# A change to a kernel

A Trainium2 kernel in raw Bass. Each change is traced through the code before it is run; then its result is given, and at the end why.

## The inputs

From the reference program:

~~~python
D_MODEL = 1024
BATCH = 1
SEQ = 1024
DEPTH = 1
CHUNK = 64
Q_BLOCK = 128
HEAD_DIM = 64
N_HEADS_A = 8
N_HEADS_B = 8
IDX_HEADS = 8
IDX_DIM = 64
TOPK_MAX = 256
ROPE_DIM = HEAD_DIM // 4
ROPE_THETA = 500000.0
N_GROUPS = 4
EXPERTS_PER_GROUP = 8
N_EXPERTS = N_GROUPS * EXPERTS_PER_GROUP
TOPK_IN_GROUP = 2
D_EXPERT = 512
EXPERT_BLOCK = 128
RMS_EPS = 1e-6
NEG_INF = -1e30
ATTN_SCALE = HEAD_DIM ** -0.5
IDX_SCALE = IDX_DIM ** -0.5
W_IN_SPLITS = (N_HEADS_A * HEAD_DIM, HEAD_DIM, HEAD_DIM, IDX_HEADS * IDX_DIM, IDX_DIM, IDX_HEADS,
               N_HEADS_B * HEAD_DIM, N_HEADS_B * HEAD_DIM, N_HEADS_B * HEAD_DIM, N_HEADS_B,
               D_MODEL, D_MODEL)
W_IN_COLS = sum(W_IN_SPLITS)
kernel_name = 'hybrid_dsa_fox_hiermoe_adaln_block'
_drawn_inputs = setup_inputs
def setup_inputs(seed: int = 0) -> dict:
    key = jax.random.key(seed)
    ks = jax.random.split(key, 24)
    L, D = DEPTH, D_MODEL
    def nrm(k, shape, scale):
        return jax.random.normal(k, shape, jnp.float32) * scale
    x = nrm(ks[0], (BATCH, SEQ, D), 1.0)
    c = nrm(ks[1], (BATCH, D), 1.0)
    start = jax.random.randint(ks[2], (BATCH, 1), 0, 64, dtype=jnp.int32) * CHUNK
    positions = (start + jnp.arange(SEQ, dtype=jnp.int32)[None, :]).astype(jnp.int32)
    return {
        'x': x,
        'c': c,
        'positions': positions,
        'w_mod': nrm(ks[3], (L, D, 6 * D), D ** -0.5),
        'b_mod': nrm(ks[4], (L, 6 * D), 0.02),
        'g_mix': 1.0 + nrm(ks[5], (L, D), 0.02),
        'w_in': nrm(ks[6], (L, D, W_IN_COLS), D ** -0.5),
        'b_forget': 2.0 + nrm(ks[7], (L, N_HEADS_B), 0.5),
        'w_out_a': nrm(ks[8], (L, N_HEADS_A * HEAD_DIM, D), (N_HEADS_A * HEAD_DIM) ** -0.5),
        'w_out_b': nrm(ks[9], (L, N_HEADS_B * HEAD_DIM, D), (N_HEADS_B * HEAD_DIM) ** -0.5),
        'w_out': nrm(ks[10], (L, D, D), D ** -0.5),
        'g_ffn': 1.0 + nrm(ks[11], (L, D), 0.02),
        'w_group': nrm(ks[12], (L, D, N_GROUPS), D ** -0.5),
        'b_group': nrm(ks[13], (L, N_GROUPS), 0.01),
        'w_router': nrm(ks[14], (L, D, N_EXPERTS), D ** -0.5),
        'b_router': nrm(ks[15], (L, N_EXPERTS), 0.01),
        'w_e_gate': nrm(ks[16], (L, N_EXPERTS, D, D_EXPERT), D ** -0.5),
        'w_e_up': nrm(ks[17], (L, N_EXPERTS, D, D_EXPERT), D ** -0.5),
        'w_e_down': nrm(ks[18], (L, N_EXPERTS, D_EXPERT, D), D_EXPERT ** -0.5),
        'g_final': 1.0 + nrm(ks[19], (D,), 0.02),
    }
def setup_inputs(seed=0):
    import zlib
    import numpy as np
    out = dict(_drawn_inputs(seed))
    spreads = {}
    factors = {'b_group': 6.754, 'b_router': 4.293, 'g_final': 2.839}
    for name, (base, spread) in spreads.items():
        noise = np.random.default_rng([zlib.crc32(name.encode()), seed]).standard_normal(out[name].shape)
        drawn = base * np.exp(spread * noise) if base else spread * noise
        out[name] = __import__('jax').numpy.asarray(drawn.astype(out[name].dtype))
    for name, factor in factors.items():
        out[name] = (out[name] * factor).astype(out[name].dtype)
    return out
~~~

## The kernel

This version passes the check below. Parts that the changes do not touch are left out, as marked.

~~~python
from contextlib import ExitStack
import numpy as np
import concourse.bass as bass
from concourse import mybir
F32 = mybir.dt.float32
F32R = mybir.dt.float32r
BF16 = mybir.dt.bfloat16
I32 = mybir.dt.int32
ALU = mybir.AluOpType
ACT = mybir.ActivationFunctionType
AX = mybir.AxisListType
ds = bass.ds
P = 128
D = 1024
S = 1024
KT = D // P
TT = S // P
HD = 64
NH = 8
PAIRS = NH // 2
# ... lines 21 to 31 left out
DQ = D // NT
# ... lines 33 to 40 left out
EPS = 1e-6
NEG = -1e30
U = 1024
# ... lines 44 to 53 left out
N_B, N_U = PAIRS * TT, 2 * PAIRS * TT
# ... lines 55 to 71 left out
        self.sem, self.n, self.i, self.per, self.n0 = sem, 0, None, 0, 0
    def up(self, ins, by=1):
# ... lines 74 to 84 left out
def build(nc, x, c, positions, w_mod, b_mod, g_mix, w_in, b_forget, w_out_a, w_out_b, w_out, g_ffn,
          w_group, b_group, w_router, b_router, w_e_gate, w_e_up, w_e_down, g_final, out):
    w_in_v = w_in[0].rearrange("(t p) n -> p t n", p=P)
    w_mod_v = w_mod[0].rearrange("(t p) n -> p t n", p=P)
    x_v = x[0].rearrange("(t p) d -> t p d", p=P)
    h2_d = nc.dram_tensor("h2_rows", (S, D), F32).ap()
    y_d = [nc.dram_tensor(f"sum_rows{z}", (S + P, D), F32).ap() for z in range(2)]
    h2_q = h2_d.rearrange("s (q d) -> (s q) d", q=NT)
    y_q = [y.rearrange("s (q d) -> (s q) d", q=NT) for y in y_d]
    cum_d = nc.dram_tensor("cum_rows", (NH, S), F32).ap()
    with ExitStack() as ctx:
        def sb(name, shape, dt=F32):
            return ctx.enter_context(nc.sbuf_tensor(name, shape, dt))
        def sem(name):
            return ctx.enter_context(nc.semaphore(name))
        ident = sb("ident", [P, P])
        upper = sb("upper", [P, P])
        ones = sb("ones", [P, P])
        small = sb("small", [P, 600])
        with nc.sbuf_tensor("arena", [P, 51 * U], F32) as arena:
            pass
        rounded = [sb(f"rounded{u}", [P, U], F32R) for u in range(51)]
        def at(u, n, shape=None):
            a = arena[:, int(u * U):int(u * U) + n]
            if shape is not None:
                names = " ".join(f"a{k}" for k in range(len(shape)))
                a = a.rearrange(f"p ({names}) -> p {names}", **{f"a{k}": s for k, s in enumerate(shape)})
            return a
        ps = ctx.enter_context(nc.psum_tensor("ps", [P, 8, 512], F32))
# ... lines 114 to 121 left out
        cT = sm(KT)
        sil = sm(KT)
        bmod = sm(16)
        gmix = sm(KT)
        a1 = sm(KT)
        sh1 = sm(KT)
        ssq = sm(TT)
        rstd = sm(TT)
        wi = sm(TT * NH, [TT, NH])
        thr_bits, cand, cnt, kneed, sigma, bitt = sm(NSB), sm(NSB), sm(NSB), sm(NSB), sm(NSB), sm(1)
        wm = sm(NSB)
        rs = sm(16)
# ... lines 134 to 142 stand in the diff
        kT = at(25, 2 * U, [2, S])
        va = at(20.5, 512, [TT, HD])
        relu = [at(30, U), at(31, U)]
        qtm = [at(32, 512, [NH, HD]), at(32.5, 512, [NH, HD])]
        ktm = [at(33, 256, [2, P]), at(33.5, 256, [2, P])]
        kraw = [at(35, P_N), at(35.21875, P_N)]
        rt = [at(34, 128 * 2, [2, NH, ROPE]), at(34.25, 128 * 2, [2, NH, ROPE])]
        rk = [at(34.5, 64, [2, 2, ROPE]), at(34.5 + 1 / 16, 64, [2, 2, ROPE])]
        fall = at(34.75, 64, [TT, NH])
        fe = at(34.75 + 1 / 16, 64, [TT, NH])
        fl = at(34.75 + 2 / 16, 64, [TT, NH])
        fx = at(34.75 + 3 / 16, 64, [TT, NH])
        late = used[0]
        cum = sm(64, [TT, NH])
        bfb = sm(8)
# ... lines 158 to 165 left out
        posi = sm(TT).bitcast(I32)
        cumT = at(36, U)
        sc = at(16, MTOT)
        bias = [[at(u, U) for u in s] for s in ((21, 22), (25, 29))]
        raw = [[at(u, U) for u in s] for s in ((23, 24), (27, 28))]
        vall = [at(u, U, [TT, P]) for u in (42, 12)]
        wB = [at(u, U, [KT, P]) for u in (11, 13, 41)]
        lg_b = [[at(u, U) for u in s] for s in ((30, 31), (32, 33), (34, 35), (36, 14))]
        lg_a = [[at(u, U) for u in s] for s in ((30, 31), (34, 34.5), (32, 33), (35, 35.5))]
# ... lines 175 to 177 left out
        oT = [[at(u, U) for u in (25, 27, 28, 29)], [at(37 + p, U) for p in range(PAIRS)]]
        junk = [at(49 + j / 2, 512).bitcast(BF16) for j in range(2)]
        eqt, pre, selt = at(11, U), at(13, U), at(42, U)
        nmax = sm(16)
        wqa = [at(8 + k / 2, 512) for k in range(6)] + [at(50, 512), at(50.5, 512)]
        atm = [at(41 + z / 2, 512, [NH, HD]) for z in range(2)]
        art = [at(15.5 + z / 4, 256, [2, NH, ROPE]) for z in range(2)]
        qaT = at(21, 4 * U, [4, S])
        bmb = at(8, 4 * U, [4, D])
        gffn = at(12, U)
        gt1, sh2, a2, gt2 = acc[2:6]
        wO = [[at(8 + 3 * z, U, [KT, P]), at(9 + 3 * z, U, [KT, P]), at(10 + 3 * z, 512, [4, P]), at(10.5 + 3 * z, 512, [4, P])]
              for z in range(2)]
        eg = [at(34 + z, U) for z in range(2)]
        mT = at(16, 8 * U, [KT, S])
        wout = at(26, 8 * U, [KT, D])
# ... lines 194 to 197 left out
        x1 = at(0, 8 * U, [TT, D])
        ytmp = [at(42 + z, U) for z in range(2)]
        sqj = at(44, 512).bitcast(BF16)
        h2 = [at(49 + z, U) for z in range(2)]
        h2T = [at(24 + z, U, [KT, P]) for z in range(2)]
        wgr = at(44.5, KT * (NG + NE), [KT, NG + NE])
        bgr = ones[:, 0:NG + NE]
        lgt = small[:, late:late + TT * (NG + NE)].rearrange("p (t e) -> p t e", t=TT)
        doff = [26 * U]
        def dsp(n, shape=None):
            a = at(doff[0] / U, n, shape)
# ... lines 209 to 230 left out
        assert doff[0] <= 33.5 * U, doff[0] / U
# ... lines 232 to 234 left out
        w_gu = [at(u, 8 * U, [2, KT, FE]) for u in (8, 16, 0)]
        w_dn = [at(u, 4 * U, [FE // P, D]) for u in (34, 38, 28)]
        xg = [at(42 + q * DQ / U, DQ) for q in range(AHEAD)]
# ... lines 238 to 245 left out
        idx_g = [ones[:, 40 + q:41 + q].bitcast(I32) for q in range(AHEAD)]
        idx_s = [ones[:, 48 + 2 * q:50 + 2 * q].bitcast(I32) for q in range(AHEAD)]
        yb = at(8, 8 * U, [TT, D])
        gfin = acc[2]
# ... lines 250 to 324 left out
        pt_copied = sem("pt_copied")
        pv_done = sem("pv_done")
        o_done = sem("o_done")
        wqa_in = sem("wqa_in")
        qa_ps = sem("qa_ps")
        qa_tm = sem("qa_tm")
        qa_rope = sem("qa_rope")
# ... lines 332 to 338 stand in the diff
        freq_ok = sem("freq_ok")
# ... lines 340 to 346 stand in the diff
        xn_ok = sem("xn_ok")
        acc_ok = sem("acc_ok")
        modp_ok = sem("modp_ok")
        mod1_ok = sem("mod1_ok")
        xt_ps = sem("xt_ps")
        xt_act = sem("xt_act")
        xt_dve = sem("xt_dve")
# ... lines 354 to 371 left out
        relu_ok = sem("relu_ok")
        score_ok = sem("score_ok")
        N_IU = NSB * NH
        def logits(n):
            return (lg_b if n < N_B else lg_a)[n % 4]
        def pT_of(n, g):
            return (pT_b if n < N_B else pT_a)[g % 4]
# ... lines 379 to 410 stand in the diff
                             w_in_v[:, kt:kt + 2, C_QA:C_QA + 512]).then_inc(wqa_in, 16)
            sp.wait_ge(cumt_sb, 1)
            sp.dma_start(cum_d, cumT[0:NH, :]).then_inc(cum_out, 16)
            sp.wait_ge(cum_out, 16)
            def bias_rows(p):
                for z in range(2):
                    sp.dma_start(bias[p % 2][z], cum_d[2 * p + z:2 * p + z + 1, :].to_broadcast([P, S])).then_inc(row_in[p % 2], 16)
# ... lines 418 to 424 left out
            for k in range(2):
                sp.dma_start(y_d[1].rearrange("(t q) (k n) -> q t k n", q=P, k=2)[:, :, k, :],
                             zeros.unsqueeze(1).to_broadcast([P, TT + 1, 512])).then_inc(zero_out, 16)
# ... lines 428 to 438 left out
            for q in range(4):
                sp.dma_start(bmb[:, q, :], b_mod[0:1, (2 + q) * D:(3 + q) * D].to_broadcast([P, D])).then_inc(bmb_in, 16)
            sp.dma_start(gffn, g_ffn[0:1, :].to_broadcast([P, D])).then_inc(bmb_in, 16)
# ... lines 442 to 462 left out
            sp.dma_start(wgr[:, :, 0:NG], w_group[0].rearrange("(t q) n -> q t n", q=P), allow_slow_non_contiguous=True).then_inc(r_in, 16)
            sp.dma_start(wgr[:, :, NG:NG + NE], w_router[0].rearrange("(t q) n -> q t n", q=P), allow_slow_non_contiguous=True).then_inc(r_in, 16)
            sp.dma_start(bgr[:, 0:NG], b_group[0:1, :].to_broadcast([P, NG])).then_inc(r_in, 16)
            sp.dma_start(bgr[:, NG:NG + NE], b_router[0:1, :].to_broadcast([P, NE])).then_inc(r_in, 16)
# ... lines 467 to 484 left out
            sp.dma_start(gfin, g_final.rearrange("(o n) -> o n", o=1).to_broadcast([P, D])).then_inc(gf_in, 16)
# ... lines 486 to 507 left out
                sp.dma_start(x1[:, t, :], y_d[0][t * P:(t + 1) * P, :]).then_inc(x_in[t], 16)
                sp.dma_start(yb[:, t, :], y_d[1][t * P:(t + 1) * P, :]).then_inc(x_in[t], 16)
            for t in range(TT):
                sp.wait_ge(f_ok, t + 1)
                sp.dma_start(out[0].rearrange("(t q) d -> t q d", q=P)[t], x1[:, t, :]).then_inc(out_ok, 16)
            sp.wait_ge(out_ok, 16 * TT)
        @block.gpsimd
        def _(pool):
# ... lines 516 to 521 stand in the diff
                pool.memset(wm[:, b:b + 1], float(WB[B0 + b] - TOPK + 1)).then_inc(freq_ok, 1)
            pool.memset(ident[:], 0.0).then_inc(pool_chain, 1)
            pool.memset(upper[:], 1.0).then_inc(pool_chain, 1)
            pool.memset(ones[:], 1.0).then_inc(consts, 1)
            chain.n = 2
            pool.wait_ge(pool_chain, 2)
            pool.affine_select(out=ident[:], in_=ident[:], compare_op=ALU.not_equal, fill=1.0, base=0,
                               pattern=[[-1, P]], channel_multiplier=1).then_inc(consts, 1)
            pool.affine_select(out=upper[:], in_=upper[:], compare_op=ALU.is_ge, fill=0.0, base=0,
                               pattern=[[1, P]], channel_multiplier=-1).then_inc(consts, 1)
            pool.wait_ge(c_in, 80)
            pool.wait_ge(consts, 3)
            for t in range(TT):
# ... lines 535 to 542 left out
                chain.up(pool.tensor_scalar(wi[:, t, :], kraw[t % 2][:, P_WI:P_WI + NH], float(np.float32(NH ** -0.5)), None, ALU.mult))
                pool.wait_ge(pool_chain, chain.now())
                pool.tensor_tensor(fall[:, t, :], kraw[t % 2][:, P_F:P_F + NH], bfb, ALU.add).then_inc(k_spread, 1)
# ... lines 546 to 550 left out
            for n in range(N_B):
# ... lines 552 to 556 left out
                for z in range(2):
                    diagonal = bias[p % 2][z][:, b * P:(b + 1) * P]
# ... lines 559 to 600 left out
                        scatter_rows(b + 2, (q + 2) % AHEAD)
                        pool.wait_ge(ye_ok, b + 2)
                        pool.wait_ge(idxs_ok, b + 1)
                        pool.sem_inc(stand, 1)
                        pool.indirect_dma_start(y_q[z], bass.IndirectOffsetOnAxis(idx_s[q][:, 0:1], 0), ye[z], None, compute_op=ALU.add).then_inc(y_out[z], 16)
                    pool.nop()
            for z in range(2):
                pool.wait_ge(y_out[z], (used + (1 - z)) // 2 * 16)
# ... lines 609 to 632 stand in the diff
                if t >= 2:
                    act.wait_ge(it_ps, t - 1)
                    act.wait_ge(rope_ok, t - 1)
                    act.wait_ge(k_spread, t - 1)
                act.activation(kraw[t % 2], ps[:, t % 2, 0:P_N], ACT.Copy).then_inc(q_copied, 1)
                act.activation(qtm[t % 2].rearrange("p h d -> p (h d)"), ps[:, 2 + t % 2, :], ACT.Copy).then_inc(q_copied, 1)
            def turned_out(t):
                act.wait_ge(it_ps, t + 1)
                act.activation(qiT[:, :, t * P:(t + 1) * P], ps[:, 4 + t % 2, :].rearrange("p (j m) -> p j m", j=4),
                               ACT.Copy).then_inc(it_copied, 1)
                act.activation(kT[:, :, t * P:(t + 1) * P], ps[:, 6 + t % 2, 0:2 * P].rearrange("p (j m) -> p j m", j=2),
                               ACT.Copy).then_inc(it_copied, 1)
# ... lines 645 to 650 left out
            act.activation(fl, fe, ACT.Exp, scale=-1.0).then_inc(f_exp, 1)
            act.wait_ge(f_exp, 1)
            act.activation(fe, fl, ACT.Ln, bias=1.0).then_inc(f_ln, 1)
            for n in range(N_IU):
                w = WB[B0 + n // NH]
                act.wait_ge(rel_ps, n + 1)
                if n >= 2:
                    act.wait_ge(score_ok, n - 1)
                b = 2 * (n % 4)
                act.activation(relu[n % 2][:, 0:w], ps[:, b:b + 2, :].rearrange("p a b -> p (a b)")[:, 0:w], ACT.Relu,
                               scale=float(HD ** -0.5)).then_inc(relu_ok, 1)
            def pj_evac(p, g):
                act.wait_ge(pj_ps, 6 * p + g + 1)
# ... lines 664 to 670 stand in the diff
                    dst = vall[p % 2][:, 4 * half:4 * half + 4, :].rearrange("q a n -> q (a n)")
                act.activation(dst, ps[:, 7, :], ACT.Copy, scale=float(HD ** -0.5) if j == 1 else 1.0).then_inc(pj_out, 1)
            def exps(n):
                b = UNITS[n][2]
                for z in range(2):
                    buf, u = logits(n)[z][:, 0:WB[b]], 2 * (n % TT) + z
                    act.wait_ge(lg_done, 2 * n + z + 1)
                    act.activation(buf, buf, ACT.Exp, bias=nmax[:, u:u + 1], scale=-1.0, accum_out=rs[:, u:u + 1]).then_inc(p_done, 1)
            def scaled(n, z):
# ... lines 680 to 682 left out
                act.activation(buf, buf, ACT.Copy, scale=rinv[:, u:u + 1]).then_inc(n_done, 1)
            def turned(n, f):
# ... lines 685 to 688 left out
                act.activation(pT_of(n, g)[:, 0:2 * len(keys) * P], ps[:, 4 + k % 2, 0:2 * len(keys) * P], ACT.Copy).then_inc(pt_copied, 1)
            def qa_copy(i):
# ... lines 691 to 693 left out
                act.activation(atm[i % 2].rearrange("p h d -> p (h d)"), ps[:, 7, :], ACT.Copy).then_inc(qa_tm, 1)
            def qa_turned(i):
                k, t = qa_turn_at(i), TILES[i]
                act.wait_ge(t_done, k + 1)
                act.activation(qaT[:, :, t * P:(t + 1) * P], ps[:, 4 + k % 2, :].rearrange("p (j m) -> p j m", j=4), ACT.Copy).then_inc(pt_copied, 1)
            def high(kt):
# ... lines 700 to 704 left out
                act.activation(h_hi[kt], hT[:, kt, :], ACT.Copy).then_inc(hhi_ok, 1)
            for g in range(4):
                pj_evac(0, g)
            for n in range(-2, N_U):
                if 1 <= n <= N_B:
                    _, p, b = UNITS[n - 1]
                    act.wait_ge(pv_done, GROUP_AT[n])
                    act.activation(oT[1][p][:, b * P:(b + 1) * P], ps[:, 6, 0:P], ACT.Copy).then_inc(o_done, 1)
# ... lines 713 to 726 left out
                elif n < N_B - TT and n % TT in PJ_AT:
                    pj_evac(n // TT + 1, PJ_AT[n % TT])
                elif N_B - TT <= n < N_B:
# ... lines 730 to 732 left out
            def high_w(slot, n_in):
                act.wait_ge(wo_in[slot], n_in)
                for g in range(2):
                    act.activation(w_hi[slot][g], wO[slot][g].rearrange("q t n -> q (t n)"), ACT.Copy).then_inc(whi_ok, 1)
# ... lines 737 to 739 left out
            def gates(i, more):
                for z in range(4):
                    act.wait_ge(g_ps, 4 * i + z + 1)
                    act.wait_ge(mg_done, 4 * i + z + 1)
                    act.activation(eg[z % 2], ps[:, 4 * (z % 2):4 * (z % 2) + 2, :].rearrange("q a n -> q (a n)"), ACT.Exp,
                                   scale=-1.0).then_inc(g_exp, 1)
# ... lines 746 to 752 left out
            for t in range(TT + 1):
                if t < TT:
# ... lines 755 to 757 left out
                    act.activation(sqj, x1[:, t, :], ACT.Square, accum_out=ssq[:, t:t + 1]).then_inc(sq2_ok, 1)
                    act.wait_ge(ms2_ok, t + 1)
                    act.activation(rstd[:, t:t + 1], ssq[:, t:t + 1], ACT.Sqrt).then_inc(sqrt2_ok, 1)
                if t >= 1:
# ... lines 762 to 765 left out
                    act.activation(h2T[u % 2].rearrange("q a n -> q (a n)"), ps[:, 4:6, :].rearrange("q a n -> q (a n)"), ACT.Copy).then_inc(h2t_ok, 1)
            act.wait_ge(g_sub, 1)
            act.activation(ex4, ex4, ACT.Exp).then_inc(g_e, 1)
            act.wait_ge(d_sub, 1)
            act.activation(ee, ee, ACT.Exp).then_inc(d_e, 1)
            act.wait_ge(used_ok, 1)
            used = act.value_load(n_used[0:1, :], min_val=1, max_val=BLOCKS)
            def xt_copy(b):
                act.wait_ge(rows_ps, b + 1)
                act.activation(xT.rearrange("q a n -> q (a n)"), ps[:, 0, 0:DQ], ACT.Copy).then_inc(xt_c, 1)
            def gate_exp(b, z):
                act.wait_ge(gu_ps, b + 1)
                act.activation(sg[z], ps[:, 2, 0:FQ], ACT.Exp, scale=-1.0).then_inc(gexp_e, 1)
            def hid_turned(b):
                act.wait_ge(ht_ps, b + 1)
                act.activation(hidT.rearrange("q a n -> q (a n)"), ps[:, 4, 0:FQ], ACT.Copy).then_inc(ht_ok, 1)
            def row_copy(q, n):
                act.wait_ge(xg_in[q], n)
                act.activation(xrow, xg[q], ACT.Copy).then_inc(xg_ok, 1)
# ... lines 785 to 801 left out
            for t in range(TT):
                act.wait_ge(x1_ok, 2 * TT + t + 1)
                if t >= 1:
                    act.wait_ge(f_sq, t)
                act.activation(sqj, x1[:, t, :], ACT.Square, accum_out=ssq[:, t:t + 1]).then_inc(f_sq, 1)
                act.wait_ge(f_ms, t + 1)
                act.activation(rstd[:, t:t + 1], ssq[:, t:t + 1], ACT.Sqrt).then_inc(f_rt, 1)
        @block.tensor
        def _(pe):
# ... lines 811 to 836 stand in the diff
                    pe.wait_ge(wi_in[1], 16)
                for kt in range(KT):
                    m = pe.matmul(ps[:, 2 + t % 2, :], hT[:, kt, t * P:(t + 1) * P], wqi[:, kt, :],
                                  start=kt == 0, stop=kt == KT - 1)
                m.then_inc(ip_ps, 1)
            def turn(t):
                pe.wait_ge(rope_ok, t + 1)
# ... lines 844 to 848 left out
                for j in range(4):
                    pe.transpose(ps[:, 4 + t % 2, j * P:(j + 1) * P], q[:, j * P:(j + 1) * P], ident[:])
                for j in range(2):
                    m = pe.transpose(ps[:, 6 + t % 2, j * P:(j + 1) * P], ktm[t % 2][:, j, :], ident[:])
# ... lines 853 to 860 left out
            for n in range(0, N_IU, 2):
                blk, h = B0 + n // NH, n % NH
# ... lines 863 to 865 left out
                for a in range(0, w, 512):
                    e = min(a + 512, w)
                    for z in range(2):
                        half = slice(z * HD, (z + 1) * HD)
                        m = pe.matmul(ps[:, 2 * ((n + z) % 4) + a // 512, 0:e - a], qiT[half, h // 2, blk * P:(blk + 1) * P],
                                      kT[half, 0, a:e], start=True, stop=True)
                        if e == w:
                            m.then_inc(rel_ps, 1)
            def pj_group(p, g):
                j, half = g // 2, g % 2
# ... lines 876 to 878 left out
                if j < 2:
                    for kt in range(KT):
                        m = pe.matmul(ps[:, 7, :], wB[j][:, kt, :], hT[:, kt, half * 512:(half + 1) * 512],
                                      start=kt == 0, stop=kt == KT - 1)
                else:
                    for a in range(4):
                        t = 4 * half + a
                        for kt in range(KT):
                            m = pe.matmul(ps[:, 7, a * P:(a + 1) * P], hT[:, kt, t * P:(t + 1) * P], wB[2][:, kt, :],
                                          start=kt == 0, stop=kt == KT - 1)
                m.then_inc(pj_ps, 1)
            def scores(n):
# ... lines 891 to 900 left out
                for a in range(0, WB[b], 512):
                    e = min(a + 512, WB[b])
                    for z in range(2):
                        half = slice(z * HD, (z + 1) * HD)
                        m = pe.matmul(ps[:, 2 * z + a // 512, 0:e - a], q[half, b * P:(b + 1) * P], k[half, a:e], start=True, stop=True)
                m.then_inc(qk_done, 1)
            def turn_p(n, f):
# ... lines 908 to 912 left out
                for i, kb in enumerate(keys):
                    for z in range(2):
                        m = pe.transpose(ps[:, 4 + k % 2, (2 * i + z) * P:(2 * i + z + 1) * P], logits(n)[z][:, kb * P:(kb + 1) * P], ident[:])
# ... lines 916 to 932 left out
            pe.matmul(ps[:, 0, 0:TT * NH], upper[:], fl.rearrange("p a b -> p (a b)"), start=True, stop=False)
            pe.matmul(ps[:, 0, 0:TT * NH], ones[:], fx.rearrange("p a b -> p (a b)"), start=False, stop=True).then_inc(cum_ps, 1)
# ... lines 935 to 937 left out
            for t in range(TT):
                m = pe.transpose(ps[0:NH, 2 + t // 4, (t % 4) * P:(t % 4 + 1) * P], cum[:, t, :], ident[:])
# ... lines 940 to 943 left out
            def qa_tile(i):
# ... lines 945 to 950 left out
                for kt in range(KT):
                    m = pe.matmul(ps[:, 7, :], hT[:, kt, t * P:(t + 1) * P], wqa[kt], start=kt == 0, stop=kt == KT - 1)
                m.then_inc(qa_ps, 1)
            def qa_turn(i):
                k = qa_turn_at(i)
                pe.wait_ge(qa_rope, i + 1)
                pe.wait_ge(pt_copied, k - 1)
                for j in range(4):
                    m = pe.transpose(ps[:, 4 + k % 2, j * P:(j + 1) * P], atm[i % 2].rearrange("p h d -> p (h d)")[:, j * P:(j + 1) * P], ident[:])
# ... lines 960 to 966 stand in the diff
                pe.matmul(ps[:, 7, :], ones[:], acc[2 + n // 2][:, (n % 2) * 512:(n % 2 + 1) * 512], start=True, stop=True).then_inc(mbc_ps, 1)
            for n in range(-2, N_U):
                if n + 2 < N_U:
                    scores(n + 2)
                groups = len(key_groups(n)) if n >= 0 else 0
                for f in range(groups):
                    turn_p(n, f)
# ... lines 974 to 979 left out
                elif n < N_B - TT and n % TT in PJ_AT:
                    pj_group(n // TT + 1, PJ_AT[n % TT])
                elif N_B - TT <= n < N_B:
                    qa_tile(n - (N_B - TT))
                elif n >= N_U - TT:
# ... lines 985 to 989 left out
            with pe.Fori(0, KT // 2) as i:
                for z in range(4):
                    slot, half = z // 2, z % 2
                    w = wO[slot]
                    if half == 0:
                        pe.wait_ge(wo_in[slot], 64 * i + 64)
                    pe.wait_ge(mg_done, 4 * i + z + 1)
                    tok = slice(half * 512, (half + 1) * 512)
                    for g in range(2):
                        for kt in range(4):
                            m = pe.matmul(ps[:, 4 * half + 2 + g, :], w[2 + g][:, kt, :], oT[g][kt][:, tok], start=kt == 0, stop=kt == 3)
                    m.then_inc(yab_ps, 1)
                    if half == 0:
                        pe.wait_ge(wlo_ok, 4 * i + z + 2)
                    pe.wait_ge(hlo_ok, KT)
                    for g in range(2):
                        for kt in range(KT):
                            rows = slice(kt * P, (kt + 1) * P)
                            w_h, h_h = w_hi[slot][g][:, rows], h_hi[kt][:, tok]
                            for k, (a, b) in enumerate(((w_h, h_h), (w_h, h_lo[kt][:, tok]), (w_lo[slot][g][:, rows], h_h))):
                                m = pe.matmul(ps[:, 4 * half + g, :], a, b,
                                              start=kt == 0 and k == 0, stop=kt == KT - 1 and k == 2)
                    m.then_inc(g_ps, 1)
            for t in range(TT + 2):
# ... lines 1014 to 1024 left out
                if 1 <= t <= TT:
# ... lines 1026 to 1029 left out
                    for kt in range(KT):
                        m = pe.transpose(ps[:, 4 + kt // 4, (kt % 4) * P:(kt % 4 + 1) * P], h2[u % 2][:, kt * P:(kt + 1) * P], ident[:])
# ... lines 1032 to 1054 left out
            def rows_turned(b):
                pe.wait_ge(xg_ok, b + 1)
                rows_t = xrow.rearrange("r (p t) -> r t p", t=NX)
                for t in range(NX):
                    m = pe.transpose(ps[:, 0, t * P:(t + 1) * P], rows_t[:, t, :], ident[:])
# ... lines 1060 to 1067 left out
            def hidden_turned(b):
                pe.wait_ge(hid_ok, b + 1)
                hid_t = hid.rearrange("r (p t) -> r t p", t=NH_T)
                for t in range(NH_T):
                    m = pe.transpose(ps[:, 4, t * P:(t + 1) * P], hid_t[:, t, :], ident[:])
# ... lines 1073 to 1121 left out
        def _(dve):
            chain = Tally(dve_chain)
            def link(ins):
                dve.wait_ge(dve_chain, chain.up(ins))
            dve.wait_ge(c_in, 80)
            link(dve.tensor_copy(pos, posi))
# ... lines 1128 to 1132 left out
            link(dve.tensor_scalar(angk, ang, float(1 / (2 * np.pi)), magic, ALU.mult, ALU.add))
            link(dve.tensor_scalar(angk, angk, -magic, None, ALU.add))
            p1 = 6.28125
            p2 = float(np.float32(np.round((2 * np.pi - p1) * 2 ** 19) / 2 ** 19))
            p3 = float(2 * np.pi - p1 - p2)
            link(dve.scalar_tensor_tensor(angr, angk, -p1, ang, ALU.mult, ALU.add))
            link(dve.scalar_tensor_tensor(angr, angk, -p2, angr, ALU.mult, ALU.add))
# ... lines 1140 to 1152 stand in the diff
                    m = dve.scalar_tensor_tensor(a, w[:, t, :], sil[:, t:t + 1], a, ALU.mult, ALU.add)
# ... lines 1154 to 1184 stand in the diff
                    dve.wait_ge(it_ps, t - 1)
                tq, tk = rt[t % 2], rk[t % 2]
                q = qtm[t % 2][:, :, 0:ROPE]
                k = kraw[t % 2][:, 0:2 * P_KA].rearrange("p (j d) -> p j d", j=2)[:, :, 0:ROPE]
                cs = cos2[:, t].rearrange("p a b -> p (a b)").unsqueeze(1)
                sn = sin2[:, t].rearrange("p a b -> p (a b)").unsqueeze(1)
                chain.up(dve.tensor_tensor(tq[:, 0], q, cs.to_broadcast([P, NH, ROPE]), ALU.mult))
                chain.up(dve.tensor_tensor(tq[:, 1], q, sn.to_broadcast([P, NH, ROPE]), ALU.mult))
                chain.up(dve.tensor_tensor(tk[:, 0], k, cs.to_broadcast([P, 2, ROPE]), ALU.mult))
                link(dve.tensor_tensor(tk[:, 1], k, sn.to_broadcast([P, 2, ROPE]), ALU.mult))
# ... lines 1195 to 1204 left out
                mod_sums(4 + t)
# ... lines 1206 to 1216 left out
            for n in range(N_IU):
                blk, h = B0 + n // NH, n % NH
# ... lines 1219 to 1221 left out
                if h == 0:
                    dve.tensor_scalar(s_blk, relu[n % 2][:, 0:w], wi[:, blk, h:h + 1], None, ALU.mult).then_inc(score_ok, 1)
                else:
                    dve.wait_ge(score_ok, n)
                    dve.scalar_tensor_tensor(s_blk, relu[n % 2][:, 0:w], wi[:, blk, h:h + 1], s_blk, ALU.mult, ALU.add).then_inc(score_ok, 1)
# ... lines 1227 to 1231 left out
            dve.tensor_copy(cum.rearrange("p a b -> p (a b)"), ps[:, 0, 0:TT * NH]).then_inc(cum_sb, 1)
            dve.wait_ge(cumt_ps, 1)
            cps = ps[0:NH, 2:4, :].rearrange("p a b -> p (a b)")
            dve.tensor_scalar(cumT[0:NH, :], cps, -1.0, None, ALU.mult).then_inc(cumt_sb, 1)
            scb = [sc[:, MOFF[b]:MOFF[b] + WB[b]] for b in range(B0, TT)]
            def count_block(op, thr, b):
                if b >= 2:
                    dve.wait_ge(dve_chain, chain.now() - 1)
                chain.up(dve.tensor_scalar(junk[b % 2][:, 0:WB[B0 + b]], scb[b], thr(b), None, op, ALU.add,
                                           accum_out=cnt[:, b:b + 1]))
            def count(op, thr):
                for b in range(NSB):
# ... lines 1244 to 1250 stand in the diff
            link(dve.tensor_scalar(kneed, wm, -1.0, float(TOPK), ALU.mult, ALU.add))
            link(dve.tensor_tensor(kneed, kneed, cnt, ALU.mult))
            link(dve.tensor_tensor(kneed, kneed, wm, ALU.add))
            for b in range(NSB):
                chain.up(dve.tensor_scalar(scb[b], scb[b], sigma[:, b:b + 1], None, ALU.mult))
            chain.up(dve.memset(thr_bits.bitcast(I32), 0))
            link(dve.memset(bitt.bitcast(I32), 1 << 30))
            def bit_set():
                link(dve.tensor_tensor(cand.bitcast(I32), thr_bits.bitcast(I32), bitt.bitcast(I32).to_broadcast([P, NSB]), ALU.bitwise_or))
# ... lines 1260 to 1278 left out
            def largest(n):
# ... lines 1280 to 1284 left out
                for z in range(2):
                    u = 2 * (n % TT) + z
                    if kind == "b":
                        added = bias[p % 2][z][:, 0:w]
# ... lines 1289 to 1294 left out
            def inverse(n):
                u = 2 * (n % TT)
                dve.wait_ge(p_done, 2 * n + 2)
                dve.reciprocal(rinv[:, u:u + 2], rs[:, u:u + 2]).then_inc(r_ok, 1)
# ... lines 1299 to 1324 left out
            def rope_a(i):
# ... lines 1326 to 1331 left out
                chain.up(dve.tensor_tensor(tq[:, 0], q, cs.to_broadcast([P, NH, ROPE]), ALU.mult))
                link(dve.tensor_tensor(tq[:, 1], q, sn.to_broadcast([P, NH, ROPE]), ALU.mult))
# ... lines 1334 to 1338 left out
            def modulate(n):
                if n == 0:
                    dve.wait_ge(bmb_in, 80)
                half = slice((n % 2) * 512, (n % 2 + 1) * 512)
                dve.wait_ge(mbc_ps, n + 1)
                dve.tensor_tensor(acc[2 + n // 2][:, half], ps[:, 7, :], bmb[:, n // 2, half], ALU.add).then_inc(mbc_ok, 1)
# ... lines 1345 to 1347 left out
            def low(kt):
                dve.wait_ge(hhi_ok, kt + 1)
                dve.tensor_tensor(h_lo[kt], hT[:, kt, :], h_hi[kt].bitcast(F32), ALU.subtract).then_inc(hlo_ok, 1)
# ... lines 1351 to 1359 left out
            for n in range(-2, N_U):
# ... lines 1361 to 1370 left out
                half = len(todo) // 2 if n + 2 < N_B else 0
                for piece in todo[:half]:
# ... lines 1373 to 1375 left out
                for piece in todo[half:]:
# ... lines 1377 to 1382 left out
            def merge(i, more):
                for z in range(4):
# ... lines 1385 to 1387 left out
                    link(dve.reciprocal(e, e))
# ... lines 1389 to 1408 left out
            for t in range(TT):
# ... lines 1410 to 1420 left out
                dve.tensor_scalar(ssq[:, t:t + 1], ssq[:, t:t + 1], 1.0 / D, EPS, ALU.mult, ALU.add).then_inc(ms2_ok, 1)
                dve.wait_ge(sqrt2_ok, t + 1)
                link(dve.reciprocal(rstd[:, t:t + 1], rstd[:, t:t + 1]))
# ... lines 1424 to 1426 left out
                link(dve.scalar_tensor_tensor(h2[t % 2], x1[:, t, :], rstd[:, t:t + 1], a2, ALU.mult, ALU.mult))
# ... lines 1428 to 1435 left out
            def first_of_max(vals, n, top, key, iota, onehot):
                link(dve.tensor_reduce(top, vals, AX.X, ALU.max))
                link(dve.tensor_tensor(key, vals, top.unsqueeze(2).to_broadcast([P, TT, n]), ALU.is_equal))
                link(dve.scalar_tensor_tensor(key, key, -2.0 * n, iota.unsqueeze(1).to_broadcast([P, TT, n]), ALU.mult, ALU.add))
                link(dve.tensor_reduce(kmin, key, AX.X, ALU.min))
                link(dve.tensor_tensor(onehot, key, kmin.unsqueeze(2).to_broadcast([P, TT, n]), ALU.is_equal))
            first_of_max(grp, NG, gmx, key4, i4, oh4)
            dve.tensor_tensor(ex4, grp, gmx.unsqueeze(2).to_broadcast([P, TT, NG]), ALU.subtract).then_inc(g_sub, 1)
            em4 = em.rearrange("q t (g e) -> q t g e", g=NG)
            link(dve.tensor_tensor(em4, exl.rearrange("q t (g e) -> q t g e", g=NG),
                                   oh4.unsqueeze(3).to_broadcast([P, TT, NG, EPG]), ALU.mult))
# ... lines 1447 to 1451 left out
            for k in range(2):
                chain.up(dve.tensor_tensor(ohe[k].rearrange("q t (g e) -> q t g e", g=NG), oh4.unsqueeze(3).to_broadcast([P, TT, NG, EPG]),
                                           oh8[k].unsqueeze(2).to_broadcast([P, TT, NG, EPG]), ALU.mult))
# ... lines 1455 to 1467 left out
            link(dve.reciprocal(g12[:, 0, :], pgr))
# ... lines 1469 to 1477 left out
            link(dve.tensor_tensor(em, ps[:, 0, 0:TT * NE].rearrange("q (t e) -> q t e", t=TT), pst.unsqueeze(1).to_broadcast([P, TT, NE]), ALU.add))
# ... lines 1479 to 1487 left out
            link(dve.tensor_tensor(in_block[:, :, 0, :], ib.unsqueeze(1).to_broadcast([P, 2 * TT, ROWS]),
                                   slot_b.unsqueeze(2).to_broadcast([P, 2 * TT, ROWS]), ALU.is_equal))
            for f, what in enumerate((tokf, g12)):
                chain.up(dve.tensor_tensor(in_block[:, :, 1 + f, :], in_block[:, :, 0, :],
                                           what.rearrange("q k t -> q (k t)").unsqueeze(2).to_broadcast([P, 2 * TT, ROWS]), ALU.mult))
            for k in range(2):
                m = dve.tensor_tensor(in_slot[:, k * TT:(k + 1) * TT, :], iq.unsqueeze(1).to_broadcast([P, TT, P]),
                                      slot_q[:, k * TT:(k + 1) * TT].unsqueeze(2).to_broadcast([P, TT, P]), ALU.is_equal)
# ... lines 1496 to 1518 left out
            def silu(b, z):
# ... lines 1520 to 1525 left out
                link(dve.reciprocal(sg[z], sg[z]))
# ... lines 1527 to 1550 left out
            for t in range(TT):
# ... lines 1552 to 1554 left out
                dve.tensor_scalar(ssq[:, t:t + 1], ssq[:, t:t + 1], 1.0 / D, EPS, ALU.mult, ALU.add).then_inc(f_ms, 1)
                dve.wait_ge(f_rt, t + 1)
                dve.reciprocal(rstd[:, t:t + 1], rstd[:, t:t + 1]).then_inc(yt_ok, 1)
                dve.wait_ge(yt_ok, 2 * TT + t + 1)
                dve.scalar_tensor_tensor(x1[:, t, :], x1[:, t, :], rstd[:, t:t + 1], gfin, ALU.mult, ALU.mult).then_inc(f_ok, 1)
_INS = ['x', 'c', 'positions', 'w_mod', 'b_mod', 'g_mix', 'w_in', 'b_forget', 'w_out_a', 'w_out_b', 'w_out', 'g_ffn',
        'w_group', 'b_group', 'w_router', 'b_router', 'w_e_gate', 'w_e_up', 'w_e_down', 'g_final']
_OUTS = [((1, S, D), 'float32')]
# ... lines 1563 to 1580 left out
~~~

## The check

Each version is built for the chip and then run in the instruction-level simulator with its race detector on. The run must end, and the outputs must be finite and agree with the reference within bounds. A version can fail by a data race, a semaphore race, a deadlock, NaN or inf, wrong values, a read of memory that it has not written, or a refusal by the build. The simulator fills memory that was never written with NaN and refuses most reads of bytes that still belong to an earlier tile.

## Change 1, to the kernel above

~~~diff
--- before.py
+++ after.py
@@ -134,9 +134,10 @@
         rinv = sm(16)
         hT = at(0, 8 * U, [KT, S])
         xs = at(37, 8 * U, [TT, D])
-        wslot = [at(8, 4 * U, [KT, 512]), at(12, 4 * U, [KT, 512])]
+        mod1 = [at(u, 4 * U, [KT, 512]) for u in (16, 21, 25, 30)]
         wsmall = at(8, KT * P_N, [KT, P_N])
-        wqi = wslot[1]
+        wqi = at(12, 4 * U, [KT, 512])
+        sq_out = [at(45 + z, U) for z in range(2)]
         acc = [at(49, U), at(50, U)] + [at(45 + j, U) for j in range(4)]
         mod2 = [at(37, 4 * U, [KT, 512]), at(41, 4 * U, [KT, 512])]
         qiT = at(21, 4 * U, [4, S])
@@ -332,7 +333,7 @@
         qa_out = sem("qa_out")
         c_in = sem("c_in")
         x_in = [sem(f"x_in{t}") for t in range(TT)]
-        mod_in = [sem(f"mod_in{k}") for k in range(2)]
+        mod_in = [sem(f"mod_in{k}") for k in range(4)]
         wi_in = [sem(f"wi_in{k}") for k in range(2)]
         stand = sem("stand")
         consts = sem("consts")
@@ -340,7 +341,7 @@
         pool_chain = sem("pool_chain")
         dve_chain = sem("dve_chain")
         silu_e = sem("silu_e")
-        silu_ok = sem("silu_ok")
+        sil_ok = sem("sil_ok")
         ssq_ok = sem("ssq_ok")
         ms_ok = sem("ms_ok")
         sqrt_ok = sem("sqrt_ok")
@@ -379,32 +380,23 @@
         block = ctx.enter_context(nc.Block())
         @block.sync
         def _(sp):
-            sp.dma_start(cT, c.rearrange("o (t p) -> p (o t)", p=P), allow_slow_non_contiguous=True).then_inc(c_in, 16)
-            sp.dma_start(bmod, b_mod[0, 0:2 * D].rearrange("(t p) -> p t", p=P), allow_slow_non_contiguous=True).then_inc(c_in, 16)
-            sp.dma_start(gmix, g_mix[0].rearrange("(t p) -> p t", p=P), allow_slow_non_contiguous=True).then_inc(c_in, 16)
-            sp.dma_start(posi, positions[0].rearrange("(t p) -> p t", p=P), allow_slow_non_contiguous=True).then_inc(c_in, 16)
-            sp.dma_start(bfb, b_forget[0:1, :].to_broadcast([P, NH])).then_inc(c_in, 16)
-            for n in range(2):
-                sp.dma_start(wslot[n], w_mod_v[:, :, n * 512:(n + 1) * 512]).then_inc(mod_in[n], 16)
             for t in range(TT):
                 sp.dma_start(xs[:, t, :], x_v[t]).then_inc(x_in[t], 16)
-            for n in range(2, 4):
-                sp.wait_ge(acc_ok, n - 1)
-                sp.dma_start(wslot[n % 2], w_mod_v[:, :, n * 512:(n + 1) * 512]).then_inc(mod_in[n % 2], 16)
-            sp.wait_ge(acc_ok, 3)
+            for n in range(4):
+                sp.dma_start(mod1[n], w_mod_v[:, :, n * 512:(n + 1) * 512]).then_inc(mod_in[n], 16)
             for a, b, n in ((C_KI, P_KI, 72), (C_KA, P_KA, 128), (C_F, P_F, NH)):
                 sp.dma_start(wsmall[:, :, b:b + n], w_in_v[:, :, a:a + n], allow_slow_non_contiguous=True).then_inc(wi_in[0], 16)
-            sp.wait_ge(acc_ok, 4)
             sp.dma_start(wqi, w_in_v[:, :, C_QI:C_QI + 512]).then_inc(wi_in[1], 16)
             sp.wait_ge(xt_ps, 16)
+            sp.wait_ge(modp_ok, 1)
             for n in range(4, 12):
                 if n >= 6:
-                    sp.wait_ge(acc_ok, n - 1)
+                    sp.wait_ge(acc_ok, n - 3)
                 sp.dma_start(mod2[n % 2], w_mod_v[:, :, n * 512:(n + 1) * 512]).then_inc(mod_in[n % 2], 16)
             sp.wait_ge(ip_ps, TT)
             for j in range(3):
                 if j == 2:
-                    sp.wait_ge(acc_ok, 12)
+                    sp.wait_ge(acc_ok, 10)
                 sp.dma_start(wB[j], w_in_v[:, :, (C_QB, C_KB, C_VB)[j]:(C_QB, C_KB, C_VB)[j] + P]).then_inc(wb_in[j], 16)
             for kt in range(0, KT, 2):
                 sp.dma_start((at(8, 3 * U, [6, 512]) if kt < 6 else at(50, U, [2, 512]))[:, kt % 6:kt % 6 + 2, :],
@@ -516,6 +508,11 @@
             chain = Tally(pool_chain)
             def link(ins):
                 pool.wait_ge(pool_chain, chain.up(ins))
+            pool.dma_start(cT, c.rearrange("o (t p) -> p (o t)", p=P), allow_slow_non_contiguous=True).then_inc(c_in, 16)
+            pool.dma_start(posi, positions[0].rearrange("(t p) -> p t", p=P), allow_slow_non_contiguous=True).then_inc(c_in, 16)
+            pool.dma_start(bmod, b_mod[0, 0:2 * D].rearrange("(t p) -> p t", p=P), allow_slow_non_contiguous=True).then_inc(c_in, 16)
+            pool.dma_start(gmix, g_mix[0].rearrange("(t p) -> p t", p=P), allow_slow_non_contiguous=True).then_inc(c_in, 16)
+            pool.dma_start(bfb, b_forget[0:1, :].to_broadcast([P, NH])).then_inc(c_in, 16)
             for j in range(HALF):
                 pool.memset(invf[:, j:j + 1], float(np.float32(THETA) ** np.float32(-2 * j / ROPE))).then_inc(freq_ok, 1)
             for b in range(NSB):
@@ -609,24 +606,32 @@
             pool.sem_inc(y_all, 1)
         @block.scalar
         def _(act):
-            act.wait_ge(c_in, 80)
-            act.activation(sil, cT, ACT.Exp, scale=-1.0).then_inc(silu_e, 1)
-            for t in range(TT):
+            def square(t):
                 act.wait_ge(x_in[t], 16)
                 if t >= 2:
                     act.wait_ge(ssq_ok, t - 1)
-                act.activation(relu[t % 2], xs[:, t, :], ACT.Square, accum_out=ssq[:, t:t + 1]).then_inc(ssq_ok, 1)
-            act.wait_ge(ms_ok, 1)
-            act.activation(rstd, ssq, ACT.Sqrt).then_inc(sqrt_ok, 1)
+                act.activation(sq_out[t % 2], xs[:, t, :], ACT.Square, accum_out=ssq[:, t:t + 1]).then_inc(ssq_ok, 1)
+            def turned_x(t):
+                act.wait_ge(xt_ps, 2 * t + 1)
+                act.activation(hT[:, 0:4, t * P:(t + 1) * P], ps[:, 2 * t % 6, :].rearrange("p (j m) -> p j m", j=4), ACT.Copy).then_inc(xt_act, 1)
+            square(0)
+            for t in range(TT):
+                if t + 1 < TT:
+                    square(t + 1)
+                act.wait_ge(ms_ok, t + 1)
+                act.activation(rstd[:, t:t + 1], ssq[:, t:t + 1], ACT.Sqrt).then_inc(sqrt_ok, 1)
+                if t >= 1:
+                    turned_x(t - 1)
+            turned_x(TT - 1)
+            act.wait_ge(c_in, 80)
+            act.activation(sil, cT, ACT.Exp, scale=-1.0).then_inc(silu_e, 1)
             act.wait_ge(ang_ok, 1)
             act.activation(sin2[:, :, 0, :], angr, ACT.Sin).then_inc(sin_ok, 1)
             act.activation(cos2[:, :, 0, :], angr, ACT.Sin, scale=0.5).then_inc(sin_ok, 1)
             act.wait_ge(mod1_ok, 2)
-            for n in range(0, 16, 2):
-                act.wait_ge(xt_ps, n + 1)
-                kt, half = n // 2, n % 2
-                act.activation(hT[:, kt, half * 512:(half + 1) * 512], ps[:, n % 7, :], ACT.Identity,
-                               bias=sh1[:, kt:kt + 1], scale=a1[:, kt:kt + 1]).then_inc(xt_act, 1)
+            act.wait_ge(xt_dve, TT)
+            for kt in (0, 3, 6):
+                act.activation(hT[:, kt, :], hT[:, kt, :], ACT.Identity, bias=sh1[:, kt:kt + 1], scale=a1[:, kt:kt + 1]).then_inc(xt_act, 1)
             act.wait_ge(consts, 3)
             def project_out(t):
                 act.wait_ge(ip_ps, t + 1)
@@ -664,7 +669,7 @@
                 j, half = g // 2, g % 2
                 if p == 0 and g == 0:
                     act.wait_ge(rel_ps, N_IU)
-                    act.wait_ge(acc_ok, 12)
+                    act.wait_ge(acc_ok, 10)
                 if j < 2:
                     dst = raw[p % 2][j][:, half * 512:(half + 1) * 512]
                 else:
@@ -811,26 +816,33 @@
             pe.wait_ge(consts, 3)
             for t in range(TT):
                 pe.wait_ge(xn_ok, t + 1)
-            for n in range(16):
-                kt, half = n // 2, n % 2
-                if n >= 7:
-                    pe.wait_ge(xt_act if (n - 7) % 2 == 0 else xt_dve, (n - 7) // 2 + 1)
-                for j in range(4):
-                    t = 4 * half + j
-                    m = pe.transpose(ps[:, n % 7, j * P:(j + 1) * P], xs[:, t, kt * P:(kt + 1) * P], ident[:])
-                m.then_inc(xt_ps, 1)
-                if n == 6:
-                    pe.wait_ge(acc_ok, 4)
-                    for k in range(2 * KT):
-                        m = pe.matmul(ps[:, 7, k:k + 1], acc[k // KT][:, (k % KT) * P:(k % KT + 1) * P], ones[:, 0:1],
-                                      start=True, stop=True)
-                    m.then_inc(modp_ok, 1)
-            pe.wait_ge(xt_act, 8)
-            pe.wait_ge(xt_dve, 8)
+                for h in range(2):
+                    if t >= 3:
+                        pe.wait_ge((xt_act, xt_dve)[h], t - 2)
+                    for j in range(4):
+                        kt = 4 * h + j
+                        m = pe.transpose(ps[:, (2 * t + h) % 6, j * P:(j + 1) * P], xs[:, t, kt * P:(kt + 1) * P], ident[:])
+                    m.then_inc(xt_ps, 1)
+            pe.wait_ge(sil_ok, 1)
+            for n in (0, 2):
+                pe.wait_ge(mod_in[n], 16)
+                for k in range(4 * n, 4 * n + 4):
+                    for kt in range(KT):
+                        m = pe.matmul(ps[:, 7, k:k + 1], mod1[n][:, kt, k % 4 * P:(k % 4 + 1) * P], sil[:, kt:kt + 1],
+                                      start=kt == 0, stop=kt == KT - 1)
+            for n in (1, 3):
+                pe.wait_ge(acc_ok, 1 + n // 2)
+                for k in range(4 * n, 4 * n + 4):
+                    m = pe.matmul(ps[:, 7, k:k + 1], acc[k // KT][:, (k % KT) * P:(k % KT + 1) * P], ones[:, 0:1], start=True, stop=True)
+            m.then_inc(modp_ok, 1)
             def project(t):
                 if t >= 2:
                     pe.wait_ge(q_copied, 2 * (t - 1))
                 for kt in range(KT):
+                    if t == 0 and kt % 3 == 0:
+                        pe.wait_ge(xt_act, TT + 1 + kt // 3)
+                    elif t == 0:
+                        pe.wait_ge(xt_dve, TT + kt - kt // 3)
                     pe.matmul(ps[:, t % 2, 0:P_N], hT[:, kt, t * P:(t + 1) * P], wsmall[:, kt, :],
                               start=kt == 0, stop=kt == KT - 1)
                 if t == 0:
@@ -960,7 +972,7 @@
                 m.then_inc(t_done, 1)
             def modulate(n):
                 if n == 0:
-                    pe.wait_ge(acc_ok, 12)
+                    pe.wait_ge(acc_ok, 10)
                     pe.wait_ge(qa_tm, TT)
                 else:
                     pe.wait_ge(mbc_ok, n)
@@ -1140,13 +1152,9 @@
             link(dve.scalar_tensor_tensor(angr, angk, -p3, angr, ALU.mult, ALU.add))
             pi = float(np.nextafter(np.float32(np.pi), np.float32(0)))
             dve.tensor_scalar(angr, angr, pi, -pi, ALU.min, ALU.max).then_inc(ang_ok, 1)
-            dve.wait_ge(silu_e, 1)
-            link(dve.tensor_scalar(sil, sil, 1.0, None, ALU.add))
-            link(dve.reciprocal(sil, sil))
-            link(dve.tensor_tensor(sil, sil, cT, ALU.mult))
             def mod_sums(n):
-                w = wslot[n % 2] if n < 4 else mod2[n % 2]
-                dve.wait_ge(mod_in[n % 2], 16 * (n // 2 + 1))
+                w = mod1[n] if n < 4 else mod2[n % 2]
+                dve.wait_ge(mod_in[n if n < 4 else n % 2], 16 if n < 4 else 16 * ((n - 4) // 2 + 2))
                 a = acc[n // 2][:, (n % 2) * 512:(n % 2 + 1) * 512]
                 link(dve.tensor_scalar(a, w[:, 0, :], sil[:, 0:1], None, ALU.mult))
                 for t in range(1, KT):
@@ -1154,31 +1162,43 @@
                     if t < KT - 1:
                         link(m)
                 m.then_inc(acc_ok, 1)
-            mod_sums(0)
+            def turned_x(t):
+                dve.wait_ge(xt_ps, 2 * t + 2)
+                dve.tensor_copy(hT[:, 4:8, t * P:(t + 1) * P], ps[:, (2 * t + 1) % 6, :].rearrange("p (j m) -> p j m", j=4)).then_inc(xt_dve, 1)
+            def mean(t):
+                dve.wait_ge(ssq_ok, t + 1)
+                dve.tensor_scalar(ssq[:, t:t + 1], ssq[:, t:t + 1], 1.0 / D, EPS, ALU.mult, ALU.add).then_inc(ms_ok, 1)
+            mean(0)
+            for t in range(TT):
+                if t + 1 < TT:
+                    mean(t + 1)
+                dve.wait_ge(sqrt_ok, t + 1)
+                link(dve.reciprocal(rstd[:, t:t + 1], rstd[:, t:t + 1]))
+                dve.tensor_scalar(xs[:, t, :], xs[:, t, :], rstd[:, t:t + 1], None, ALU.mult).then_inc(xn_ok, 1)
+                if t >= 1:
+                    turned_x(t - 1)
+            dve.wait_ge(silu_e, 1)
+            link(dve.tensor_scalar(sil, sil, 1.0, None, ALU.add))
+            link(dve.reciprocal(sil, sil))
+            dve.tensor_tensor(sil, sil, cT, ALU.mult).then_inc(sil_ok, 1)
+            turned_x(TT - 1)
+            dve.wait_ge(sil_ok, 1)
             mod_sums(1)
-            dve.wait_ge(ssq_ok, TT)
-            dve.tensor_scalar(ssq, ssq, 1.0 / D, EPS, ALU.mult, ALU.add).then_inc(ms_ok, 1)
-            dve.wait_ge(sqrt_ok, 1)
-            link(dve.reciprocal(rstd, rstd))
-            for t in range(TT):
-                dve.tensor_scalar(xs[:, t, :], xs[:, t, :], rstd[:, t:t + 1], None, ALU.mult).then_inc(xn_ok, 1)
-            mod_sums(2)
             mod_sums(3)
             dve.wait_ge(modp_ok, 1)
             dve.tensor_tensor(sh1, ps[:, 7, 0:KT], bmod[:, 0:KT], ALU.add).then_inc(mod1_ok, 1)
             link(dve.tensor_tensor(a1, ps[:, 7, KT:2 * KT], bmod[:, KT:2 * KT], ALU.add))
             dve.scalar_tensor_tensor(a1, a1, 1.0, gmix, ALU.add, ALU.mult).then_inc(mod1_ok, 1)
+            dve.wait_ge(mod1_ok, 2)
+            dve.wait_ge(xt_act, TT)
+            for kt in range(KT):
+                if kt % 3:
+                    dve.tensor_scalar(hT[:, kt, :], hT[:, kt, :], a1[:, kt:kt + 1], sh1[:, kt:kt + 1], ALU.mult, ALU.add).then_inc(xt_dve, 1)
             dve.wait_ge(sin_ok, 2)
             link(dve.tensor_tensor(cos2[:, :, 1, :], cos2[:, :, 0, :], cos2[:, :, 0, :], ALU.mult))
             chain.up(dve.tensor_scalar(cos2[:, :, 0, :], cos2[:, :, 1, :], -2.0, 1.0, ALU.mult, ALU.add))
             link(dve.tensor_scalar(sin2[:, :, 1, :], sin2[:, :, 0, :], -1.0, None, ALU.mult))
             link(dve.tensor_copy(cos2[:, :, 1, :], cos2[:, :, 0, :]))
-            dve.wait_ge(mod1_ok, 2)
-            for n in range(1, 16, 2):
-                dve.wait_ge(xt_ps, n + 1)
-                kt, half = n // 2, n % 2
-                dve.tensor_scalar(hT[:, kt, half * 512:(half + 1) * 512], ps[:, n % 7, :], a1[:, kt:kt + 1],
-                                  sh1[:, kt:kt + 1], ALU.mult, ALU.add).then_inc(xt_dve, 1)
             for t in range(TT):
                 dve.wait_ge(q_copied, 2 * (t + 1))
                 if t >= 2:
@@ -1244,7 +1264,7 @@
                     count_block(op, thr, b)
                 dve.wait_ge(dve_chain, chain.now())
             dve.wait_ge(freq_ok, HALF + NSB)
-            dve.wait_ge(acc_ok, 12)
+            dve.wait_ge(acc_ok, 10)
             count(ALU.is_ge, lambda b: 0.0)
             link(dve.tensor_scalar(cnt, cnt, float(TOPK), None, ALU.is_ge))
             chain.up(dve.tensor_scalar(sigma, cnt, 2.0, -1.0, ALU.mult, ALU.add))
~~~

### Trace

1. Hunks in order.
- Buffers: `wslot` goes. `mod1` takes units 16-19, 21-24, 25-28, 30-33; `wqi` is named at 12-15; `sq_out` is at 45, 46.
- Semaphores: `mod_in` grows to four and `silu_ok` becomes `sil_ok`.
- SP: the five small loads leave; x goes first, then four `mod1` loads without waits, then `wsmall` and `wqi`; a `modp_ok` wait is added; `acc_ok` thresholds drop by two.
- Pool: the five small loads enter at its head.
- ACT: per-tile squares, square roots and PSUM copies, then an in-place affine on `hT` slices 0, 3, 6.
- PE: transposes per token tile in banks 0-5; modulation chunks 0 and 2 by matmul, 1 and 3 by DVE sums; waits inside `project(0)`.
- DVE: the matching per-tile work, `mod_sums(1)`, `mod_sums(3)`, and the affine on slices 1, 2, 4, 5, 7. Three further `acc_ok` waits become 10.

2. Do the new regions collide? `hT` is 0-7, `wsmall` is 8 x 224 floats = 1.75 units from 8, `wqi` 12-15, `xs` 37-44, `acc` 45-50. `mod1[3]` ends at 34, where `rt` starts. Later tenants include `sc` (16), `qiT` (21), `kT` (25), `relu` (30, 31), `qtm` (32) and `ktm` (33). Their printed writers follow `ip_ps`, `it_ps` or `rel_ps`, all after PE's `modp_ok`; PE read chunks 0 and 2 itself and waited `acc_ok` 2 for DVE's reads of chunks 1 and 3. The homes of the angle tables and of `zeros` are left out, so nothing is claimed about them.

3. Does `sq_out` meet `acc[2]` and `acc[3]`? `mod_sums(4)` writes unit 45 in the rope loop, after `mean(7)` waited `ssq_ok` 8. All squares have finished by then. Between squares, `act.wait_ge(ssq_ok, t - 1)` covers reuse two tiles back.

4. `mod_in` counts. Chunks 0..3 bring each of the four to 16. Chunk 4 brings `mod_in[0]` to 32, and `16 * ((n - 4) // 2 + 2)` gives 32 for n=4, 48 for n=6, 80 for n=10. Could chunk 4 satisfy PE's `mod_in[0]` wait of 16? SP issues it only after `modp_ok`, behind that wait. DVE's wait on `mod_in[1]` lies before `modp_ok` likewise.

5. `acc_ok` counts. `mod_sums(1)` gives 1, `(3)` gives 2, `(4)` gives 3, `(11)` gives 10. SP at n=6 waits 3, meaning chunk 4 has been consumed; n=11 waits 8, meaning chunk 9. The constants 10 are the full count. PE waits 1 before k=4..7 and `1 + 3 // 2` = 2 before k=12..15.

6. First trip of the normalisation. ACT issues square 0 and square 1, then waits `ms_ok` 1. DVE's `mean(0)` needs `ssq_ok` 1; `mean(1)` needs 2 and does not need a square root. ACT writes rstd column 0, DVE inverts it, waits on its chain and scales `xs` tile 0. PE turns tile 0 on `xn_ok` 1, bringing `xt_ps` to 2. ACT's t=1 then runs `turned_x(0)` on `xt_ps` 1, DVE's on 2.

7. Middle trip, t=3, for deadlock. PE writes bank 0 after `xt_act` 1 and bank 1 after `xt_dve` 1. Those are `turned_x(0)` on the two engines, which use `2 * t % 6` = 0 and `(2 * t + 1) % 6` = 1. Neither needs `xn_ok` 4. ACT at t=2 wants `ms_ok` 3, which `mean(2)` gives inside DVE's t=1, before that engine's `turned_x(0)`. No cycle.

8. Last trip. PE t=7 needs `xn_ok` 8 and both counts at 5, then writes banks 2 and 3. ACT finishes `turned_x(7)` and only then makes `sil`; DVE waits `silu_e` before its own `turned_x(7)`. PE's t=7 asks only for DVE copies through tile 4, so ACT can reach `silu_e`. `sil_ok` then frees PE, DVE gives chunks 1 and 3, and `modp_ok` and `mod1_ok` follow. ACT's `xt_dve` 8 and DVE's `xt_act` 8 precede neither engine's increment to 8. The loop closes.

9. Modulation matmul. For k=9, chunk 2 supplies columns 128..255, which is global column 1152 = 9 x 128. Reduction is over `kt` with `sil[:, kt:kt+1]`. Does `start` for one column disturb another in bank 7? The Trainium skill's PSUM page says `first_mm` clears bits, not data, for the bank and quadrants. Each column's eight matmuls end before the next column starts, so no open sum loses its bits. Only the second halves of `acc[0]` and `acc[1]` are written, and only those are read: k=4..7 and 12..15 give columns 512..1023.

10. Bank 7 afterwards. DVE reads it for `sh1` and `a1`, and `project(0)` waits on `xt_dve` counts that follow those reads. PE reuses the bank later still.

11. `project(0)` waits. `xt_act` goes 9, 10, 11 for kt 0, 3, 6, and `TT + 1 + kt // 3` matches. `xt_dve` goes 9..13 for kt 1, 2, 4, 5, 7, and `TT + kt - kt // 3` gives 9, 10, 11, 12, 13. The first wait also covers ACT's old reads of bank 0. No wait on `wi_in[0]` is printed; lines around the call of `project` are left out and the change deletes none.

12. Same-engine reads of `hT`. ACT's affine on slices 0 and 3 reads what its own `turned_x` wrote, with a wait on `xt_dve` but none on `xt_act`. DVE's slices 4, 5, 7 likewise lack an `xt_dve` wait. Is anything else ordering them? ACT's `silu_e` comes from an instruction after `turned_x(7)`; DVE waits it, then come `sil_ok`, PE, `modp_ok`, `mod1_ok` 2, and ACT waits that. DVE's `turned_x(7)` is followed by the linked sums of `mod_sums(1)`, whose completions DVE waits on. The Trainium skill's TensorE page calls ACT and DVE strict FIFO, and its VectorE page says that one intervening DVE op or the semaphore removes the stale read. The argument therefore needs a later instruction's completion to imply the earlier one's. That is the weakest link, supported but not counted directly. The cross-engine parts are direct: slice 6 by `xt_dve` 8, slices 1 and 2 by `xt_act` 8.

13. Pool loads. Five loads add 80 to `c_in`; DVE, ACT and Pool wait 80 before using them, and `bmod` and `gmix` are read by DVE after its wait. Plain copies are legal from that queue.

14. Moved waits on loads. `wsmall` and `wqi` now land in units that no printed earlier tenant holds. `mod2` overwrites `xs` after `xt_ps` 16. `wB[2]` at 41 waits `acc_ok` 10.

15. Values. `hT` becomes x times rstd, turned, then `a1` and `sh1` per partition: the same formula, with only summation order altered in two chunks.

16. Weighing. Counts, banks and bytes close on the printed lines, and no certain fault appears. The riskiest access is the in-place affine over an engine's own copies, closed by the `silu_e` to `mod1_ok` chain and by `mod_sums` links. If it failed, it would be as a data race. The forecast is that the version passes.

Verdict before the run: it passes the check (chance of passing: 80 in 100).

### Result

The version passed the check. It also gave the right result on a Trainium2 chip.

## Why change 1 passed

A near version failed with a semaphore race:

~~~text
SemaphoreRace: PE (I-2734) waits for semaphore $208 mod_in0 >= 16, which can be met by SP (I-60) (incremented it to 16) and also by SP (I-69) (incremented it to 32): on hardware the wait may pass after either.
~~~

From that version to this one:

~~~diff
--- before.py
+++ after.py
@@ -389,4 +389,5 @@
             sp.dma_start(wqi, w_in_v[:, :, C_QI:C_QI + 512]).then_inc(wi_in[1], 16)
             sp.wait_ge(xt_ps, 16)
+            sp.wait_ge(modp_ok, 1)
             for n in range(4, 12):
                 if n >= 6:
~~~

The place where the near version broke is the reuse of `mod_in`. SP starts four `mod1` loads, one semaphore each, but chunk 4 of `w_mod` increments `mod_in[0]` again, from 16 to 32. PE still has `pe.wait_ge(mod_in[n], 16)` ahead for chunk 0.

The older guard, `sp.wait_ge(xt_ps, 16)`, covers only the overwrite of `xs`. PE reaches 16 with its last transposes, before `pe.wait_ge(sil_ok, 1)` and the `mod_in` wait. The near version had that guard alone, and the message names PE's wait on `mod_in0 >= 16`, which SP's increment to 16 or to 32 can meet.

`sp.wait_ge(modp_ok, 1)` closes this. PE raises `modp_ok` after its waits on `mod_in[0]` and `mod_in[2]`, and after `acc_ok` 2. DVE gives `acc_ok` 2 only past its waits on `mod_in[1]` and `mod_in[3]`. So every wait for 16 has passed before chunk 4 or 5 is issued.

The rule in the message is that one threshold must not be open to two increments when the later one is ordered neither after the wait nor after the increment that the wait counted. The Trainium skill's DMA page gives the hardware reason: two DMAs in flight on one semaphore can fill each other's count. No run of the near version on a chip is shown.

The trace in hindsight. The forecast was right. Step 4 decided it: it asked whether chunk 4 could satisfy PE's wait and closed that with "SP issues it only after `modp_ok`, behind that wait", adding DVE's wait on `mod_in[1]`. That is the fault of the near version.

Step 2's figure "8 x 224 floats" is unsupported and probably wrong: `P_N` is not printed, 224 is only the spacing of the two `kraw` buffers, and the three printed loads fill 72 + 128 + 8 = 208 columns while `project` reads all `P_N` of them. Either size ends before `wqi`, so the step's conclusion stands.

Step 16 put the greatest risk on the in-place affine of step 12; the near run points to `mod_in` instead. The pass, on the simulator and the chip, agrees with step 12's ordering. Step 2 on the angle tables and `zeros`, and step 11 on `wi_in[0]`, rested on left-out lines.

To carry over. When a change lets a later DMA increment a semaphore whose earlier threshold another engine may still await, check that the DMA's issue is ordered behind that wait itself or behind the increments that it counts, not merely behind the last read of the buffer it overwrites.
